# A change to a kernel

A Trainium2 kernel in Tile for eight cores. Each change is traced through the code before it is run; then its result is given, and at the end why.

## The reference

~~~python
import jax, jax.numpy as jnp
from jax import lax
import numpy as np
D_MODEL = 1024
BATCH = 1
SEQ = 2048
DEPTH = 1
MEM_LEN = 256
N_MIXERS = 2
CHUNK = 64
NORM_EPS = 1e-6
GLA_HEADS = 4
GLA_DK = (D_MODEL // 2) // GLA_HEADS
GLA_DV = D_MODEL // GLA_HEADS
GLA_GATE_RANK = 16
GLA_TAU = 16.0
HGRN_EXPAND = 128
HGRN_HEADS = D_MODEL // HGRN_EXPAND
HGRN_DF = HGRN_EXPAND
HGRN_FDIM = HGRN_HEADS * HGRN_DF
HGRN_DI = D_MODEL // HGRN_HEADS
XA_HEADS = 4
XA_DH = 128
XA_DIM = XA_HEADS * XA_DH
MLP_HIDDEN = 4 * D_MODEL
MIX_OUT_DIM = D_MODEL + XA_DIM
GLA_SPLITS = (GLA_HEADS * GLA_DK, GLA_HEADS * GLA_DK, GLA_HEADS * GLA_DV, GLA_GATE_RANK, D_MODEL, XA_DIM)
HGRN_SPLITS = (HGRN_FDIM, HGRN_FDIM, D_MODEL, D_MODEL, XA_DIM)
GLA_IN_DIM = sum(GLA_SPLITS)
HGRN_IN_DIM = sum(HGRN_SPLITS)
kernel_name = "hybrid_gla_hgrn2_memxattn_sqrelu"
def rms_norm(x, gain):
    x32 = x.astype(jnp.float32)
    y = x32 * lax.rsqrt(jnp.mean(x32 * x32, axis=-1, keepdims=True) + NORM_EPS)
    return (y * gain.astype(jnp.float32)).astype(x.dtype)
def split_cols(a, sizes):
    idx = [int(v) for v in np.cumsum(sizes)[:-1]]
    return jnp.split(a, idx, axis=-1)
def chunked_gated_linear_attention(q, k, v, log_decay):
    B, T, H, dk = q.shape
    dv = v.shape[-1]
    n = T // CHUNK
    def to_chunks(a):
        return a.astype(jnp.float32).reshape(B, n, CHUNK, H, a.shape[-1]).transpose(1, 0, 3, 2, 4)
    causal = jnp.tril(jnp.ones((CHUNK, CHUNK), dtype=bool))[None, None, :, :, None]
    def step(S, inp):
        qb, kb, vb, gb = inp
        b = jnp.cumsum(gb, axis=2)
        rel = jnp.exp(jnp.where(causal, b[:, :, :, None, :] - b[:, :, None, :, :], -jnp.inf))
        attn = jnp.einsum('bhtd,bhsd,bhtsd->bhts', qb, kb, rel)
        o = (jnp.einsum('bhtd,bhdv->bhtv', qb * jnp.exp(b), S)
             + jnp.einsum('bhts,bhsv->bhtv', attn, vb))
        b_last = b[:, :, -1, :]
        S = (jnp.exp(b_last)[..., None] * S
             + jnp.einsum('bhsd,bhsv->bhdv', kb * jnp.exp(b_last[:, :, None, :] - b), vb))
        return S, o
    S0 = jnp.zeros((B, H, dk, dv), jnp.float32)
    _, o = lax.scan(step, S0, (to_chunks(q), to_chunks(k), to_chunks(v), to_chunks(log_decay)))
    return o.transpose(1, 0, 3, 2, 4).reshape(B, T, H, dv)
def gla_branch(h, w_in, w_gate2, b_gate, out_gain):
    B, T, _ = h.shape
    q, k, v, g_lr, r, xq = split_cols(h @ w_in, GLA_SPLITS)
    q = q.reshape(B, T, GLA_HEADS, GLA_DK) * (GLA_DK ** -0.5)
    k = k.reshape(B, T, GLA_HEADS, GLA_DK)
    v = v.reshape(B, T, GLA_HEADS, GLA_DV)
    z = (g_lr @ w_gate2 + b_gate).astype(jnp.float32)
    log_alpha = (jax.nn.log_sigmoid(z) / GLA_TAU).reshape(B, T, GLA_HEADS, GLA_DK)
    o = chunked_gated_linear_attention(q, k, v, log_alpha)
    o = rms_norm(o, out_gain) * jax.nn.silu(r.astype(jnp.float32)).reshape(B, T, GLA_HEADS, GLA_DV)
    return o.reshape(B, T, D_MODEL).astype(h.dtype), xq
def hgrn2_branch(h, w_in, lower_bound, out_gain):
    B, T, _ = h.shape
    q, f, i, g, xq = split_cols(h @ w_in, HGRN_SPLITS)
    q = jax.nn.silu(q).reshape(B, T, HGRN_HEADS, HGRN_DF) * (HGRN_DF ** -0.5)
    lb = lower_bound.astype(jnp.float32)
    forget = lb + (1.0 - lb) * jax.nn.sigmoid(f.astype(jnp.float32))
    k = (1.0 - forget).reshape(B, T, HGRN_HEADS, HGRN_DF)
    log_f = jnp.log(forget).reshape(B, T, HGRN_HEADS, HGRN_DF)
    i = i.reshape(B, T, HGRN_HEADS, HGRN_DI)
    o = chunked_gated_linear_attention(q, k, i, log_f)
    o = rms_norm(o, out_gain) * jax.nn.silu(g.astype(jnp.float32)).reshape(B, T, HGRN_HEADS, HGRN_DI)
    return o.reshape(B, T, D_MODEL).astype(h.dtype), xq
def memory_cross_attention(xq, m, w_kv):
    B, T, _ = xq.shape
    km, vm = split_cols(m @ w_kv, (XA_DIM, XA_DIM))
    qh = xq.reshape(B, T, XA_HEADS, XA_DH)
    km = km.reshape(B, -1, XA_HEADS, XA_DH)
    vm = vm.reshape(B, -1, XA_HEADS, XA_DH)
    scores = jnp.einsum('bthd,bmhd->bhtm', qh, km).astype(jnp.float32) * (XA_DH ** -0.5)
    p = jax.nn.softmax(scores, axis=-1).astype(vm.dtype)
    out = jnp.einsum('bhtm,bmhd->bthd', p, vm)
    return out.reshape(B, T, XA_DIM)
def sq_relu_mlp(h, w_up, w_down):
    u = jax.nn.relu(h @ w_up)
    return (u * u) @ w_down
def setup_float32(seed: int = 0) -> dict:
    key = jax.random.key(0)
    ks = jax.random.split(key, 20)
    n_gla = len(range(0, DEPTH, N_MIXERS))
    n_hgrn = len(range(1, DEPTH, N_MIXERS))
    f32 = jnp.float32
    def w(k, shape, fan_in):
        return jax.random.normal(k, shape, f32) * (fan_in ** -0.5)
    def gain(k, shape):
        return 1.0 + 0.02 * jax.random.normal(k, shape, f32)
    return {
        "x": jax.random.normal(ks[0], (BATCH, SEQ, D_MODEL), f32),
        "mem": jax.random.normal(ks[1], (BATCH, MEM_LEN, D_MODEL), f32),
        "norm_mix": gain(ks[2], (DEPTH, D_MODEL)),
        "norm_mem": gain(ks[3], (DEPTH, D_MODEL)),
        "w_kv": w(ks[4], (DEPTH, D_MODEL, 2 * XA_DIM), D_MODEL),
        "w_out": w(ks[5], (DEPTH, MIX_OUT_DIM, D_MODEL), MIX_OUT_DIM),
        "norm_mlp": gain(ks[6], (DEPTH, D_MODEL)),
        "w_up": w(ks[7], (DEPTH, D_MODEL, MLP_HIDDEN), D_MODEL),
        "w_down": w(ks[8], (DEPTH, MLP_HIDDEN, D_MODEL), MLP_HIDDEN),
        "gla_w_in": w(ks[9], (n_gla, D_MODEL, GLA_IN_DIM), D_MODEL),
        "gla_w_gate2": w(ks[10], (n_gla, GLA_GATE_RANK, GLA_HEADS * GLA_DK), GLA_GATE_RANK),
        "gla_b_gate": 0.1 * jax.random.normal(ks[11], (n_gla, GLA_HEADS * GLA_DK), f32),
        "gla_out_gain": gain(ks[12], (n_gla, GLA_DV)),
        "hgrn_w_in": w(ks[13], (n_hgrn, D_MODEL, HGRN_IN_DIM), D_MODEL),
        "hgrn_lower_bounds": 0.1 * jax.random.normal(ks[14], (DEPTH, HGRN_FDIM), f32),
        "hgrn_out_gain": gain(ks[15], (n_hgrn, HGRN_DI)),
        "final_norm": gain(ks[16], (D_MODEL,)),
    }
def reference_float32(x, mem, norm_mix, norm_mem, w_kv, w_out, norm_mlp, w_up, w_down,
              gla_w_in, gla_w_gate2, gla_b_gate, gla_out_gain,
              hgrn_w_in, hgrn_lower_bounds, hgrn_out_gain, final_norm):
    p = jax.nn.softmax(hgrn_lower_bounds.astype(jnp.float32), axis=0)
    lower_bounds = jnp.cumsum(p, axis=0) - p[0]
    for i in range(DEPTH):
        j = i // N_MIXERS
        h = rms_norm(x, norm_mix[i])
        m = rms_norm(mem, norm_mem[i])
        if i % N_MIXERS == 0:
            y_mix, xq = gla_branch(h, gla_w_in[j], gla_w_gate2[j], gla_b_gate[j], gla_out_gain[j])
        else:
            y_mix, xq = hgrn2_branch(h, hgrn_w_in[j], lower_bounds[i], hgrn_out_gain[j])
        y_mem = memory_cross_attention(xq, m, w_kv[i])
        x = x + jnp.concatenate([y_mix, y_mem.astype(y_mix.dtype)], axis=-1) @ w_out[i]
        x = x + sq_relu_mlp(rms_norm(x, norm_mlp[i]), w_up[i], w_down[i])
    return rms_norm(x, final_norm)
_drawn_inputs = setup_float32
def setup_float32(seed=0):
    import zlib
    import numpy as np
    out = dict(_drawn_inputs(seed))
    spreads = {}
    factors = {'norm_mix': 2.81,
     'norm_mem': 8.0,
     'norm_mlp': 9.997,
     'gla_out_gain': 18.874,
     'final_norm': 8.103}
    for name, (base, spread) in spreads.items():
        noise = np.random.default_rng([zlib.crc32(name.encode()), seed]).standard_normal(out[name].shape)
        drawn = base * np.exp(spread * noise) if base else spread * noise
        out[name] = __import__('jax').numpy.asarray(drawn.astype(out[name].dtype))
    for name, factor in factors.items():
        out[name] = (out[name] * factor).astype(out[name].dtype)
    return out
def setup_inputs():
    return {k: jnp.asarray(v).astype(jnp.bfloat16) for k, v in setup_float32(0).items()}
def reference(**inputs):
    out = reference_float32(**{k: v.astype(jnp.float32) for k, v in inputs.items()})
    return jax.tree.map(lambda v: v.astype(jnp.bfloat16), out)
~~~

## The kernel

This version passes the check below.

~~~python
from contextlib import ExitStack
import numpy as np
import concourse.bass as bass
import concourse.tile as tile
from concourse import mybir
from concourse.libnrt import PhysicalAddress
from concourse.replica_groups import get_dma_mask_from_physical, logical_to_physical_core_id
BF = mybir.dt.bfloat16
F32 = mybir.dt.float32
ALU = mybir.AluOpType
ACTF = mybir.ActivationFunctionType
AX = mybir.AxisListType
ENG = mybir.EngineType
P = 128
D = 1024
KT = D // P
TOK = 256
NT = TOK // P
H = 4
DV = 256
EPS = 1e-6
ITAU = 1.0 / 16.0
QS = float(P) ** -0.5
LIM = 1100.0
GROUPS = [list(range(8))]
EIGHT = ("core_a", "core_b", "hbm")
def input_shard_spec():
    return {
        "x": (None, EIGHT, None),
        "mem": (None, EIGHT, None),
        "w_kv": (None, None, EIGHT),
    }
def kernel(tc: tile.TileContext, ins: dict, outs: list) -> None:
    nc = tc.nc
    V, S, G, T = nc.vector, nc.scalar, nc.gpsimd, nc.tensor
    out = outs[0]
    w_in = ins["gla_w_in"][0].rearrange("(k p) c -> p k c", p=P)
    w_out = ins["w_out"][0].rearrange("(k p) c -> p k c", p=P)
    w_up = ins["w_up"][0].rearrange("(k p) c -> p k c", p=P)
    w_down = ins["w_down"][0].rearrange("(k p) c -> p k c", p=P)
    half = np.zeros((8, P, 2), np.float32)
    half[:4, :, 0] = 1.0
    half[4:, :, 1] = 1.0
    half_d = nc.inline_tensor(half.reshape(8 * P, 2), name="half")
    with ExitStack() as es:
        cst = es.enter_context(tc.sbuf_pool(name="cst", bufs=1))
        wp = es.enter_context(tc.sbuf_pool(name="wp", bufs=10))
        ps = es.enter_context(tc.psum_pool(name="ps", bufs=8))
        sm = es.enter_context(tc.sbuf_pool(name="sm", bufs=4))
        tr = es.enter_context(tc.sbuf_pool(name="tr", bufs=9))
        gla_es = ExitStack()
        gl = gla_es.enter_context(tc.sbuf_pool(name="gl", bufs=1))
        es.enter_context(tc.manual_schedule(
            engines={ENG.PE, ENG.Activation, ENG.DVE, ENG.Pool, ENG.SP}))
        def b2(shape, dt=BF):
            return tr.tile(shape, dt, name="b2")
        def f4(shape, dt):
            return gl.tile(shape, dt, name="f4", bufs=4)
        def bank(dt=F32):
            return ps.tile([P, 512 if dt == F32 else 1024], dt, name="bank")
        loads = []
        gates = []
        flag = cst.tile([1, 2], F32, name="flag")
        def load(dst, src, ahead=2):
            i = nc.sync.dma_start(out=dst, in_=src)
            while gates:
                tc.add_manual_dep(
                    i.ins, gates.pop().ins.name,
                    mybir.DependencyInfo(mybir.DependencyClass.Sync, mybir.DependencyReason.DATA),
                    reason="exchange ahead of weights",
                )
            if len(loads) >= ahead:
                tc.add_manual_dep(
                    i.ins, loads[-ahead].ins.name,
                    mybir.DependencyInfo(mybir.DependencyClass.Sync, mybir.DependencyReason.DATA),
                    reason="bounded load queue",
                )
            loads.append(i)
            return i
        xn = cst.tile([P, NT, D], BF, name="xn")
        xv = ins["x"][0].rearrange("(t p) d -> p t d", p=P)
        for c in range(2):
            nc.sync.dma_start(out=xn[:, :, c * 512 : c * 512 + 512], in_=xv[:, :, c * 512 : c * 512 + 512])
        rows = cst.tile([32, P], BF, name="rows")
        S.dma_start(out=rows[0:8, :], in_=ins["norm_mix"][0].rearrange("(k p) -> k p", p=P))
        S.preload_act_table_set("natural_log_exp_and_others")
        wg2 = cst.tile([P, 512], BF, name="wg2")
        w_g = cst.tile([P, KT, 32], BF, name="w_g")
        zero = cst.tile([P, P], BF, name="zero")
        V.memset(zero[:], 0.0)
        V.memset(wg2[:], 0.0)
        V.memset(w_g[:], 0.0)
        S.dma_start(out=wg2[16:17, :], in_=ins["gla_b_gate"][:])
        def win(c0):
            w = wp.tile([P, KT, 512], BF, name="w")
            load(w[:], w_in[:, :, c0 : c0 + 512])
            return w
        w_k = wp.tile([P, KT, 512], BF, name="w")
        for c in range(4):
            load(w_k[:, 2 * c : 2 * c + 2, :], w_in[:, 2 * c : 2 * c + 2, 512:1024], 4)
            if c == 1:
                memn = gl.tile([32, D], BF, name="memn")
                load(memn[:], ins["mem"][0], 4)
            if c == 2:
                with nc.allow_non_contiguous_dma("narrow gate projection"):
                    load(w_g[:, :, 0:16], w_in[:, :, 2048:2064], 4)
        w_v = [wp.tile([P, KT, 512], BF, name="w") for _ in range(2)]
        for n in range(2):
            for c in range(2):
                load(
                    w_v[n][:, 4 * c : 4 * c + 4, :],
                    w_in[:, 4 * c : 4 * c + 4, 1024 + n * 512 : 1536 + n * 512], 4,
                )
        wkv = gl.tile([P, KT, P], BF, name="wkv")
        load(wkv[:], ins["w_kv"][0].rearrange("(k p) c -> p k c", p=P))
        w_q = win(0)
        w_xq = win(3088)
        def wrow(src, c):
            w = wp.tile([P, 4, D], BF, name="w")
            load(w[:], src[:, 4 * c : 4 * c + 4, :])
            return w
        def gate_next(on):
            gates.append(on)
        ones = cst.tile([P, TOK], F32, name="ones")
        V.memset(ones[:], 1.0)
        epst = cst.tile([P, 1], F32, name="epst")
        V.memset(epst[:], EPS)
        onesb = cst.tile([P, P], BF, name="onesb")
        V.memset(onesb[:], 1.0)
        glr = cst.tile([P, TOK], BF, name="glr")
        onet = cst.tile([P, 1], F32, name="onet")
        V.memset(onet[:], 1.0)
        mhalf = cst.tile([P, H], F32, name="mhalf")
        V.memset(mhalf[:], -0.5)
        eyes = cst.tile([P, 2 * P], BF, name="eyes")
        ident, mask = eyes[:, 0:P], eyes[:, P : 2 * P]
        G.memset(eyes[:], 1.0)
        G.affine_select(ident, ident, [[1, P]], ALU.is_equal, 0.0, base=0, channel_multiplier=-1)
        brow = cst.tile([P, 2], F32, name="brow")
        G.tensor_copy(brow[:, 0:1], ident[:, 16:17])
        G.tensor_scalar(brow[:, 1:2], brow[:, 0:1], -1.0, 1.0, ALU.mult, ALU.add)
        G.affine_select(mask, mask, [[1, P]], ALU.is_ge, 0.0, base=0, channel_multiplier=-1)
        for q in range(4):
            G.dma_start(out=wg2[q * 32 : q * 32 + 16, :], in_=ins["gla_w_gate2"][0])
        at = gl.tile([P, H * NT, P], BF, name="at")
        G.memset(at[64:128, :, 0:64], 0.0)
        sout = gl.tile([P, 8, P], BF, name="sout")
        G.memset(sout[:, 0, :], 0.0)
        sst = gl.tile([P, 8, 132], BF, name="sst")
        G.memset(sst[:, :, 128:132], 0.0)
        def warm(n):
            pw = bank()
            for _ in range(n):
                T.matmul(pw[:, 0:P], zero[:], zero[:], start=True, stop=True)
        warm(22)
        def rstd_act(ms, nm):
            ln = sm.tile(list(ms.shape), F32, name="ln_" + nm)
            S.activation(ln[:], ms, ACTF.Ln, bias=epst[:])
            r = sm.tile(list(ms.shape), F32, name="rs_" + nm)
            S.activation(r[:], ln[:], ACTF.Exp, scale=-0.5)
            return r
        def transpose8(dst, src):
            for k in range(KT):
                T.transpose(dst[:, k * P : (k + 1) * P], src[:, k * P : (k + 1) * P], ident)
        def gained(dst, pt, gain, k0):
            V.tensor_tensor(
                dst, pt[:, 0 : 4 * P].rearrange("p (k t) -> p k t", k=4),
                gain[:, k0 : k0 + 4].unsqueeze(2).to_broadcast([P, 4, P]), ALU.mult,
            )
        hT = gl.tile([P, KT, TOK], BF, name="hT")
        msx = cst.tile([P, NT], F32, name="msx")
        ptx = [bank(BF) for _ in range(4)]
        def x_transpose(i):
            t, k0 = i // 2, i % 2 * 4
            for k in range(4):
                T.transpose(ptx[i][:, k * P : (k + 1) * P], xn[:, t, (k0 + k) * P : (k0 + k + 1) * P], ident)
        def x_gained(i):
            t, k0 = i // 2, i % 2 * 4
            gained(hT[:, k0 : k0 + 4, t * P : (t + 1) * P], ptx[i], g_mix, k0)
        rows2 = cst.tile([32, P], BF, name="rows2")
        r0 = 0
        for nm in ("gla_out_gain", "norm_mem", "norm_mlp"):
            n = ins[nm].shape[-1] // P
            G.dma_start(out=rows2[r0 : r0 + n, :], in_=ins[nm][0].rearrange("(k p) -> k p", p=P))
            r0 += n
        isv = cst.tile([P, 2], F32, name="isv")
        pid = G.partition_id()
        G.dma_start(out=isv[:], in_=half_d[bass.ds(pid * P, P), :])
        msp = cst.tile([P, 2, NT], F32, name="msp")
        def x_square(c, t):
            junk = b2([P, D])
            S.activation(
                junk[:, 0:512], xn[:, t, c * 512 : c * 512 + 512], ACTF.Square, scale=1.0 / 32.0,
                accum_out=msp[:, c, t : t + 1],
            )
        ptr = bank(BF)
        T.transpose(ptr[:, 0:8], rows[0:8, :], ident[0:8, 0:8])
        g_mix = cst.tile([P, 8], F32, name="g_mix")
        V.tensor_copy(g_mix[:], ptr[:, 0:8])
        x_transpose(0)
        for c in range(2):
            for t in range(NT):
                x_square(c, t)
        x_gained(0)
        for i in (2, 1, 3):
            x_transpose(i)
            if i == 3:
                V.tensor_tensor(msx[:], msp[:, 0, :], msp[:, 1, :], ALU.add)
            x_gained(i)
        ln = sm.tile([P, NT], F32, name="ln_x")
        S.activation(ln[:], msx[:], ACTF.Ln, bias=epst[:])
        rsx = cst.tile([P, NT], F32, name="rsx")
        S.activation(rsx[:], ln[:], ACTF.Exp, scale=-0.5)
        msm = cst.tile([32, 1], F32, name="msm")
        junk = b2([P, D])
        S.activation(junk[0:32, :], memn[:], ACTF.Square, scale=1.0 / 32.0, accum_out=msm[:])
        lnm = sm.tile([32, 1], F32, name="ln_m")
        S.activation(lnm[:], msm[:], ACTF.Ln, bias=epst[0:32, :])
        rsm = sm.tile([32, 1], F32, name="rs_m")
        S.activation(rsm[:], lnm[:], ACTF.Exp, scale=-0.5)
        rhb = sm.tile([P, NT], BF, name="rhb")
        rlo = sm.tile([P, NT], F32, name="rlo")
        diag = b2([P, 2, NT, P])
        V.tensor_copy(rhb[:], rsx[:])
        for t in range(NT):
            V.tensor_scalar(diag[:, 0, t, :], ident, rsx[:, t : t + 1], None, ALU.mult)
        V.tensor_tensor(rlo[:], rsx[:], rhb[:], ALU.subtract)
        for t in range(NT):
            V.tensor_scalar(diag[:, 1, t, :], ident, rlo[:, t : t + 1], None, ALU.mult)
        hrs = cst.tile([P, NT], F32, name="hrs")
        G.tensor_scalar(hrs[:], rsx[:], 0.5, None, ALU.mult)
        ihr2 = cst.tile([P, NT], F32, name="ihr2")
        G.tensor_scalar(ihr2[:], msx[:], EPS, 4.0, ALU.add, ALU.mult)
        fold = {}
        for w, dt in ((64, BF), (32, BF), (32, F32)):
            m = cst.tile([P, P], dt, name="fold%d%s" % (w, "f" if dt == F32 else "b"))
            for c in range(0, P, w):
                for b in range(0, P, w):
                    G.tensor_copy(m[b : b + w, c : c + w], ident[b : b + w, b : b + w])
            fold[w, dt] = m
        pks = [bank() for _ in range(H)]
        def k_quarter(kq):
            for c in range(H):
                for k in (2 * kq, 2 * kq + 1):
                    T.matmul(
                        pks[c][:, 0:TOK], w_k[:, k, c * P : (c + 1) * P], hT[:, k, :],
                        start=k == 0, stop=k == KT - 1,
                    )
        k_quarter(0)
        k_quarter(1)
        k_quarter(2)
        pg = bank()
        pr = bank()
        for i in range(2):
            T.matmul(
                pr[:, 0:TOK], onesb[:], diag[:, i].rearrange("p t f -> p (t f)"), start=i == 0, stop=i == 1
            )
        for k in (0, 2, 4, 6, 1, 3, 5, 7):
            q = k // 2 * 32
            T.matmul(
                pg[q : q + 32, 0:TOK], w_g[:, k, :], hT[:, k, :], start=k % 2 == 0, stop=k % 2 == 1,
                tile_position=(0, q),
            )
        rsG = cst.tile([P, TOK], F32, name="rsG")
        S.activation(rsG[:], pr[:, 0:TOK], ACTF.Identity, scale=brow[:, 1:2], bias=brow[:, 0:1])
        rsB = cst.tile([P, TOK], F32, name="rsB")
        S.copy(rsB[:], pr[:, 0:TOK])
        V.scalar_tensor_tensor(glr[:], pg[:, 0:TOK], brow[:, 0:1], rsG[:], ALU.add, ALU.mult)
        mn = b2([P, D])
        V.tensor_scalar(mn[0:32, :], memn[:], rsm[:], None, ALU.mult)
        def proj_T(w, dst, c2, scale, between=None, out=True):
            pb = bank()
            for c in range(2):
                cc_ = c2 * 2 + c
                for k in range(KT):
                    T.matmul(
                        pb[:, c * TOK : (c + 1) * TOK], w[:, k, cc_ * P : (cc_ + 1) * P],
                        hT[:, k, :], start=k == 0, stop=k == KT - 1,
                    )
                if c == 0 and between is not None:
                    between()
            o = dst[:, c2 * 2 : c2 * 2 + 2, :]
            pv = pb[:].rearrange("p (c t) -> p c t", c=2)
            rb = rsB[:].unsqueeze(1).to_broadcast([P, 2, TOK])
            def put(c=None):
                sl = slice(0, 2) if c is None else slice(c, c + 1)
                V.scalar_tensor_tensor(o[:, sl], pv[:, sl], scale, rb[:, sl], ALU.mult, ALU.mult)
            if not out:
                return put
            put()
        kT = gl.tile([P, H, TOK], BF, name="kT")
        absz = f4([P, H, TOK], F32)
        bc = gl.tile([P, H, TOK], F32, name="bc")
        pzs = []
        def gate_z():
            for h2 in range(2):
                pz = bank()
                for hh in range(2):
                    h = h2 * 2 + hh
                    T.matmul(
                        pz[:, hh * TOK : (hh + 1) * TOK], wg2[:, h * P : (h + 1) * P], glr[:],
                        start=True, stop=True,
                    )
                pzs.append(pz)
                az = absz[:, h2 * 2 : h2 * 2 + 2, :]
                S.activation(az, pz[:].rearrange("p (h t) -> p h t", h=2), ACTF.Abs)
                S.activation(az, az, ACTF.Exp, scale=-1.0)
                S.activation(az, az, ACTF.Ln, bias=onet[:])
        k_quarter(3)
        gate_z()
        for c in range(H):
            V.tensor_tensor(kT[:, c, :], pks[c][:, 0:TOK], rsB[:], ALU.mult)
        ptr = bank(BF)
        T.transpose(ptr[:, 0:18], rows2[0:18, :], ident[0:18, 0:18])
        gcol = cst.tile([P, 18], F32, name="gcol")
        V.tensor_copy(gcol[:], ptr[:, 0:18])
        g_out, g_mem, g_mlp = gcol[:, 0:2], gcol[:, 2:10], gcol[:, 10:18]
        pt = bank(BF)
        for k in range(KT):
            T.transpose(pt[:, k * 32 : k * 32 + 32], mn[0:32, k * P : (k + 1) * P], ident[0:32, 0:32])
        mTs = gl.tile([P, KT, 32], BF, name="mTs")
        V.tensor_tensor(
            mTs[:], pt[:, 0:256].rearrange("p (k t) -> p k t", k=KT),
            g_mem.unsqueeze(2).to_broadcast([P, KT, 32]), ALU.mult,
        )
        mT = f4([P, 8, 256], BF)
        with tc.collective(replica_groups=GROUPS, shared_outs=[mT[:]], sems=1) as cc:
            cc.remote_dma_broadcast_einops(
                mT[:], mTs[:].rearrange("p k t -> p (k t)"), remote_sem=cc.sems[0],
                repeat="R p f -> S p R f",
            )
            cc.wait_inc(cc.sems[0], 16, acquire=[mT[:]])
        bes = cst.tile([P, H], F32, name="bes")
        kh = b2([P, H, TOK])
        def gate_half(h2):
            sl = slice(h2 * 2, h2 * 2 + 2)
            V.scalar_tensor_tensor(
                absz[:, sl, :], pzs[h2][:].rearrange("p (h t) -> p h t", h=2), 0.0, absz[:, sl, :],
                ALU.min, ALU.subtract,
            )
            for h in (h2 * 2, h2 * 2 + 1):
                V.tensor_tensor_scan(bc[:, h, :], ones[:], absz[:, h, :], 0.0, ALU.mult, ALU.add)
            V.tensor_scalar(bes[:, sl], bc[:, sl, TOK - 1], ITAU, None, ALU.mult)
            e = b2([P, 2, TOK])
            for hh in range(2):
                h = h2 * 2 + hh
                S.activation(e[:, hh, :], bc[:, h, :], ACTF.Exp, bias=bes[:, h : h + 1], scale=-ITAU)
            return e
        def kh_mult(h2, e):
            sl = slice(h2 * 2, h2 * 2 + 2)
            V.tensor_tensor(kh[:, sl, :], kT[:, sl, :], e[:], ALU.mult)
        vt = gl.tile([P, NT, D], BF, name="vt")
        def v_out(n, t, pb, eng):
            o = vt[:, t, n * 512 : (n + 1) * 512]
            if eng is S:
                S.activation(o, pb[:], ACTF.Identity, scale=rsx[:, t : t + 1])
            else:
                for c in range(2):
                    V.tensor_scalar(
                        o[:, c * DV : (c + 1) * DV], pb[:, c * DV : (c + 1) * DV],
                        rsx[:, t : t + 1], None, ALU.mult,
                    )
        def v_mm(n, t, pb, ks):
            for k in ks:
                T.matmul(
                    pb[:], hT[:, k, t * P : (t + 1) * P], w_v[n][:, k, :],
                    start=k == 0, stop=k == KT - 1,
                )
        gate_e = [gate_half(0)]
        pvs = [bank(), bank()]
        for ks in (range(4), range(4, KT)):
            for t in range(NT):
                v_mm(0, t, pvs[t], ks)
        for t in range(NT):
            v_out(0, t, pvs[t], S)
        gate_e.append(gate_half(1))
        khn = gl.tile([P, H * NT, P], BF, name="khn")
        def kh_transpose(h2):
            pt = bank(BF)
            for i in range(4):
                h = h2 * 2 + i // NT
                T.transpose(pt[:, i * P : (i + 1) * P], kh[:, h, (i % NT) * P : (i % NT + 1) * P], ident)
            V.tensor_copy(khn[:, h2 * 4 : h2 * 4 + 4, :].rearrange("p i d -> p (i d)"), pt[:, 0:512])
        def state_local(h2, eng):
            pb = bank()
            for hh in range(2):
                h = h2 * 2 + hh
                for t in range(NT):
                    T.matmul(
                        pb[:, hh * DV : (hh + 1) * DV], khn[:, h * NT + t, :],
                        vt[:, t, h * DV : (h + 1) * DV], start=t == 0, stop=t == NT - 1,
                    )
            o, i = sst[:, h2 * 4 : h2 * 4 + 4, 0:P], pb[:].rearrange("p (s d) -> p s d", s=4)
            if eng is V:
                V.tensor_copy(o, i)
            else:
                S.copy(o, i)
        def decays(n, m, ref):
            w = f4([P, n, m], F32)
            b = bc[:].rearrange("p h t -> p (h t)").rearrange("p (n m) -> p n m", n=n)
            G.tensor_tensor(w[:], b, b[:, :, ref : ref + 1].to_broadcast([P, n, m]), ALU.subtract)
            return w
        def exp_to(dst, src, sign):
            S.activation(dst, src, ACTF.Exp, scale=sign * ITAU)
        qT = gl.tile([P, H, TOK], BF, name="qT")
        kh_mult(0, gate_e[0])
        kh_mult(1, gate_e[1])
        wd = decays(16, 64, 31)
        wb = decays(8, P, 63)
        wa = decays(H, TOK, P - 1)
        pvs = [bank(), bank()]
        v_mm(1, 0, pvs[0], range(KT))
        v_out(1, 0, pvs[0], S)
        v_mm(1, 1, pvs[1], range(KT))
        beh = sst[:, :, 128].rearrange("p (h s) -> p h s", s=2)
        bel = sst[:, :, 129].rearrange("p (h s) -> p h s", s=2)
        be = bc[:, :, TOK - 1].unsqueeze(2).to_broadcast([P, H, 2])
        V.tensor_copy(beh, be)
        V.tensor_tensor(bel, be, beh, ALU.subtract)
        kh_transpose(0)
        kh_transpose(1)
        v_out(1, 1, pvs[1], V)
        kvm = gl.tile([P, TOK], BF, name="kvm")
        pk = bank()
        for k in range(KT):
            T.matmul(
                pk[:, 0:TOK].rearrange("p (r t) -> p r t", r=8), wkv[:, k, :],
                mT[:, :, k * 32 : k * 32 + 32], start=k == 0, stop=k == KT - 1,
            )
        kvr = gl.tile([P, 2, TOK], BF, name="kvr")
        S.copy(kvr[:, 0, :], pk[:, 0:TOK])
        S.activation(kvr[:, 1, :], pk[:, 0:TOK], ACTF.Identity, scale=isv[:, 0:1])
        state_local(0, V)
        pt = bank(BF)
        for m in range(2):
            T.transpose(pt[:, m * P : (m + 1) * P], kvr[:, 0, m * P : (m + 1) * P], ident)
        V.scalar_tensor_tensor(kvm[:], pt[:, 0:TOK], isv[:, 1:2], kvr[:, 1, :], ALU.mult, ALU.add)
        state_local(1, S)
        rcv = gl.tile([P, 8, 132], BF, name="rcv")
        kva = gl.tile([P, 8, TOK], BF, name="kva")
        with tc.collective(replica_groups=GROUPS, shared_outs=[rcv[:], kva[:]], sems=2) as cc:
            cc.remote_dma_broadcast_einops(
                rcv[:], sst[:], remote_sem=cc.sems[0], rearrange="R P S F -> S P R F"
            )
            cc.remote_dma_broadcast_einops(
                kva[:], kvm[:], remote_sem=cc.sems[1], repeat="R p f -> S p R f"
            )
            sent = G.memset(flag[:, 0:1], 0.0)
            cc.wait_inc(cc.sems[0], 16, acquire=[rcv[:]])
            cc.wait_inc(cc.sems[1], 16, acquire=[kva[:]])
        gate_next(sent)
        w_r = [win(2064), win(2576)]
        V.tensor_scalar(wd[:], wd[:], LIM, -LIM, ALU.min, ALU.max)
        e1, e2 = b2([P, 16, 64]), b2([P, 16, 64])
        exp_to(e1[:], wd[:], -1.0)
        eb = b2([P, 8, P])
        exp_to(eb[:, :, 0:64], wb[:, :, 0:64], -1.0)
        exp_to(eb[:, :, 64:128], wb[:, :, 64:128], 1.0)
        qd = gl.tile([P, 16, 64], BF, name="qd")
        kd = gl.tile([P, 16, 64], BF, name="kd")
        qb = gl.tile([P, 8, 64], BF, name="qb")
        kb = gl.tile([P, 8, 64], BF, name="kb")
        k16 = kT[:].rearrange("p h t -> p (h t)").rearrange("p (n m) -> p n m", n=16)
        q16 = qT[:].rearrange("p h t -> p (h t)").rearrange("p (n m) -> p n m", n=16)
        k8 = kT[:].rearrange("p h t -> p (h t)").rearrange("p (n m) -> p n m", n=8)
        q8 = qT[:].rearrange("p h t -> p (h t)").rearrange("p (n m) -> p n m", n=8)
        V.tensor_tensor(kd[:], e1[:], k16, ALU.mult)
        V.tensor_tensor(kb[:], k8[:, :, 0:64], eb[:, :, 0:64], ALU.mult)
        q_out = proj_T(w_q, qT, 0, QS, out=False)
        aj = cst.tile([P, 8], F32, name="aj")
        V.tensor_tensor(aj[:], rcv[:, :, 128], rcv[:, :, 129], ALU.add)
        S.activation(aj[:], aj[:], ACTF.Exp, scale=ITAU)
        acc = gl.tile([P, 8, P], F32, name="acc")
        G.tensor_copy(sout[:, 1, :], rcv[:, 0, 0:P])
        for r in range(1, 7):
            V.scalar_tensor_tensor(
                acc[:, r + 1, :], rcv[:, 0, 0:P] if r == 1 else acc[:, r, :], aj[:, r : r + 1],
                rcv[:, r, 0:P], ALU.mult, ALU.add,
            )
            G.tensor_copy(sout[:, r + 1, :], acc[:, r + 1, :])
            if r in (2, 4):
                q_out(r // 2 - 1)
        proj_T(w_q, qT, 1, QS)
        sin = gl.tile([P, 8, P], BF, name="sin")
        with tc.collective(replica_groups=GROUPS, shared_outs=[sin[:]], sems=1) as cc:
            cc.remote_dma_broadcast_einops(
                sin[:], sout[:], remote_sem=cc.sems[0], rearrange="R P S F -> S P R F"
            )
            sent = G.memset(flag[:, 1:2], 0.0)
            cc.wait_inc(cc.sems[0], 16, acquire=[sin[:]])
        sinv = sin[:].rearrange("p s d -> p (s d)").rearrange("p (h v) -> p h v", h=H)
        gate_next(sent)
        w_o = [None] * 3
        for c in range(3):
            w_o[c] = wrow(w_out, c)
        exp_to(e2[:], wd[:], 1.0)
        ea = b2([P, H, TOK])
        exp_to(ea[:, :, 0:P], wa[:, :, 0:P], -1.0)
        exp_to(ea[:, :, P:TOK], wa[:, :, P:TOK], 1.0)
        qa = gl.tile([P, H, P], BF, name="qa")
        ka = gl.tile([P, H, P], BF, name="ka")
        qi = gl.tile([P, H, TOK], BF, name="qi")
        ei = b2([P, H, TOK])
        exp_to(ei[:], bc[:], 1.0)
        S.preload_act_table_set("exp_and_others")
        V.tensor_tensor(qd[:], e2[:], q16, ALU.mult)
        V.tensor_tensor(qb[:], q8[:, :, 64:128], eb[:, :, 64:128], ALU.mult)
        V.tensor_tensor(ka[:], kT[:, :, 0:P], ea[:, :, 0:P], ALU.mult)
        V.tensor_tensor(qa[:], qT[:, :, P:TOK], ea[:, :, P:TOK], ALU.mult)
        sg = gl.tile([P, NT, D], BF, name="sg")
        def proj_r(n, t, out=True):
            pb = bank()
            for k in range(KT):
                T.matmul(
                    pb[:], hT[:, k, t * P : (t + 1) * P], w_r[n][:, k, :],
                    start=k == 0, stop=k == KT - 1,
                )
            th = b2([P, 512])
            S.activation(th[:], pb[:], ACTF.Tanh, scale=hrs[:, t : t + 1])
            def put():
                V.scalar_tensor_tensor(
                    sg[:, t, n * 512 : (n + 1) * 512], th[:], 1.0, pb[:], ALU.add, ALU.mult
                )
            if not out:
                return put
            put()
        xqT = b2([P, H, TOK])
        proj_T(w_xq, xqT, 0, QS)
        proj_T(w_xq, xqT, 1, QS)
        V.tensor_tensor(qi[:], qT[:], ei[:], ALU.mult)
        r00 = proj_r(0, 0, False)
        at01 = gl.tile([P, H, P], BF, name="at01")
        def intra():
            for g in range(2):
                pb = bank()
                eng = V
                for ii in range(4):
                    i = g * 4 + ii
                    o = ii * P
                    T.matmul(pb[0:64, o : o + 64], kd[:, 2 * i, :], qd[:, 2 * i, :], start=True, stop=True)
                    T.matmul(pb[0:64, o + 64 : o + 128], kb[:, i, :], qb[:, i, :], start=True, stop=True)
                    T.matmul(pb[64:128, o + 64 : o + 128], kd[:, 2 * i + 1, :], qd[:, 2 * i + 1, :], start=True, stop=True)
                pv = pb[:].rearrange("p (i t) -> p i t", i=4)
                eng.tensor_tensor(
                    at[0:64, g * 4 : g * 4 + 4, :], pv[0:64],
                    mask[0:64, :].unsqueeze(1).to_broadcast([64, 4, P]), ALU.mult,
                )
                eng.tensor_tensor(
                    at[64:128, g * 4 : g * 4 + 4, 64:128], pv[64:128, :, 64:128],
                    mask[64:128, 64:128].unsqueeze(1).to_broadcast([64, 4, 64]), ALU.mult,
                )
            pb = bank()
            for h in range(H):
                T.matmul(pb[:, h * P : (h + 1) * P], ka[:, h, :], qa[:, h, :], start=True, stop=True)
            S.copy(at01[:].rearrange("p h t -> p (h t)"), pb[:])
        yT = gl.tile([P, 12, TOK], BF, name="yT")
        def o_mm(t, out=True):
            pos = [bank(), bank()]
            ss = sm.tile([P, H], F32, name="ss_o")
            for h in range(H):
                o = pos[h // 2][:, (h % 2) * DV : (h % 2 + 1) * DV]
                vs = [vt[:, tt, h * DV : (h + 1) * DV] for tt in range(NT)]
                T.matmul(o, at[:, h * NT + t, :], vs[t], start=True, stop=False)
                if t == 1:
                    T.matmul(o, at01[:, h, :], vs[0], start=False, stop=False)
                T.matmul(o, qi[:, h, t * P : (t + 1) * P], sinv[:, h, :], start=False, stop=True)
            def squares():
                for h in range(H):
                    o = pos[h // 2][:, (h % 2) * DV : (h % 2 + 1) * DV]
                    junk = b2([P, DV])
                    S.activation(junk[:], o, ACTF.Square, scale=1.0 / 16.0, accum_out=ss[:, h : h + 1])
            if not out:
                return (pos, ss), squares
            squares()
            return pos, ss
        def o_norm(t, pos, ss):
            ro = sm.tile([P, H], F32, name="ro")
            G.tensor_scalar(ro[:], ss[:], EPS, ihr2[:, t : t + 1], ALU.add, ALU.mult)
            G.tensor_tensor(ro[:], ro[:], mhalf[:], ALU.pow)
            return ro
        def o_gate(t, pos, ro):
            yn = b2([P, D])
            for h in range(H):
                V.scalar_tensor_tensor(
                    yn[:, h * DV : (h + 1) * DV], pos[h // 2][:, (h % 2) * DV : (h % 2 + 1) * DV],
                    ro[:, h : h + 1], sg[:, t, h * DV : (h + 1) * DV], ALU.mult, ALU.mult,
                )
            return yn
        def y_transpose(t, yn):
            pt = bank(BF)
            transpose8(pt, yn)
            for h2 in range(2):
                V.tensor_tensor(
                    yT[:, h2 * 4 : h2 * 4 + 4, t * P : (t + 1) * P].rearrange("p (h k) t -> p h k t", k=2),
                    pt[:, h2 * 512 : h2 * 512 + 512].rearrange("p (h k t) -> p h k t", h=2, k=2),
                    g_out.unsqueeze(1).unsqueeze(3).to_broadcast([P, 2, 2, P]), ALU.mult,
                )
        pT = f4([P, H, 2, TOK], BF)
        def scores(t, between=None):
            pe = b2([P, H, TOK])
            den = sm.tile([P, H], F32, name="den")
            for h2 in range(2):
                pb = bank()
                for hh in range(2):
                    h = h2 * 2 + hh
                    T.matmul(
                        pb[:, hh * TOK : (hh + 1) * TOK], xqT[:, h, t * P : (t + 1) * P], kva[:, h, :],
                        start=True, stop=True,
                    )
                nm = sm.tile([P, 2], F32, name="nm")
                V.tensor_reduce(nm[:], pb[:].rearrange("p (h m) -> p h m", h=2), AX.X, ALU.max, negate=True)
                if h2 == 0 and between is not None:
                    between()
                for hh in range(2):
                    h = h2 * 2 + hh
                    S.activation(
                        pe[:, h, :], pb[:, hh * TOK : (hh + 1) * TOK], ACTF.Exp,
                        bias=nm[:, hh : hh + 1], accum_out=den[:, h : h + 1],
                    )
            return pe, den
        def p_norm(pes):
            pe, den = pes
            V.reciprocal(den[:], den[:])
            for h in range(H):
                V.tensor_scalar(pe[:, h, :], pe[:, h, :], den[:, h : h + 1], None, ALU.mult)
        def p_transpose(t, pes):
            ptb = bank(BF)
            for i in range(8):
                T.transpose(
                    ptb[:, i * P : (i + 1) * P], pes[0][:, i // 2, (i % 2) * P : (i % 2 + 1) * P], ident
                )
            S.copy(
                pT[:, :, :, t * P : (t + 1) * P],
                ptb[:].rearrange("p (h m t) -> p h m t", h=H, m=2),
            )
        pes0 = scores(0, r00)
        pes1 = scores(1)
        intra()
        p_norm(pes0)
        proj_r(1, 0)
        p_norm(pes1)
        proj_r(0, 1)
        o_mm0 = o_mm(0)
        ro0 = o_norm(0, *o_mm0)
        o_mm1, squares1 = o_mm(1, False)
        p_transpose(0, pes0)
        p_transpose(1, pes1)
        squares1()
        ro1 = o_norm(1, *o_mm1)
        yns = [o_gate(0, o_mm0[0], ro0)]
        r11 = proj_r(1, 1, False)
        y_transpose(0, yns[0])
        r11()
        yns.append(o_gate(1, o_mm1[0], ro1))
        for h2 in range(2):
            pb = bank()
            for hh in range(2):
                h = h2 * 2 + hh
                for m in range(2):
                    T.matmul(
                        pb[:, hh * TOK : (hh + 1) * TOK], kva[:, 4 + h, m * P : (m + 1) * P], pT[:, h, m, :],
                        start=m == 0, stop=m == 1,
                    )
            S.copy(yT[:, 8 + h2 * 2 : 10 + h2 * 2, :].rearrange("p h t -> p (h t)"), pb[:])
        ups = []
        def up_load():
            c = len(ups)
            w = wp.tile([P, KT, 512], BF, name="w")
            load(w[:], w_up[:, :, c * 512 : (c + 1) * 512])
            ups.append(w)
        for _ in range(7):
            up_load()
        x2 = cst.tile([P, NT, D + 4], F32, name="x2")
        x2b = cst.tile([P, NT, D], BF, name="x2b")
        h2T = cst.tile([P, KT, TOK], BF, name="h2T")
        pbs = {}
        def outp(t, n, ks):
            if (t, n) not in pbs:
                pbs[t, n] = bank()
            for k in ks:
                T.matmul(
                    pbs[t, n][:], yT[:, k, t * P : (t + 1) * P],
                    w_o[k // 4][:, k % 4, n * 512 : (n + 1) * 512], start=k == 0, stop=k == 11,
                )
        def resid(t, n, dst):
            sl = slice(n * 512, n * 512 + 512)
            V.tensor_tensor(dst[:, t, sl], pbs[t, n][:], xn[:, t, sl], ALU.add)
        def h2_transpose(t):
            pt = bank(BF)
            transpose8(pt, x2b[:, t, :])
            for h2 in range(2):
                gained(h2T[:, h2 * 4 : h2 * 4 + 4, t * P : (t + 1) * P], pt[:, h2 * 512 : h2 * 512 + 512], g_mlp, h2 * 4)
        M, Y = range(8, 12), range(8)
        outp(0, 0, Y)
        outp(0, 0, M)
        resid(0, 0, x2b)
        outp(0, 1, Y)
        y_transpose(1, yns[1])
        outp(0, 1, M)
        resid(0, 1, x2b)
        outp(1, 0, Y)
        outp(1, 0, M)
        resid(1, 0, x2b)
        outp(1, 1, Y)
        h2_transpose(0)
        outp(1, 1, M)
        resid(1, 1, x2b)
        resid(0, 0, x2)
        resid(0, 1, x2)
        gla_es.close()
        ml = es.enter_context(tc.sbuf_pool(name="ml", bufs=1, reuse_waits="tile"))
        uT = ml.tile([P, 32, TOK], BF, name="uT")
        def up_part(c, t):
            pb = bank()
            for j in range(4):
                for k in range(KT):
                    T.matmul(
                        pb[:, j * P : (j + 1) * P], ups[c][:, k, j * P : (j + 1) * P],
                        h2T[:, k, t * P : (t + 1) * P], start=k == 0, stop=k == KT - 1,
                    )
            ru = b2([P, 512])
            S.activation(ru[:], pb[:], ACTF.Relu)
            rv = ru[:].rearrange("p (j t) -> p j t", j=4)
            V.tensor_tensor(uT[:, c * 4 : c * 4 + 4, t * P : (t + 1) * P], rv, rv, ALU.mult)
        def up_full(c, j2):
            pb = bank()
            for jj in range(2):
                j = j2 * 2 + jj
                for k in range(KT):
                    T.matmul(
                        pb[:, jj * TOK : (jj + 1) * TOK], ups[c][:, k, j * P : (j + 1) * P], h2T[:, k, :],
                        start=k == 0, stop=k == KT - 1,
                    )
            ru = b2([P, 512])
            S.activation(ru[:], pb[:], ACTF.Relu)
            V.tensor_tensor(
                uT[:, c * 4 + j2 * 2 : c * 4 + j2 * 2 + 2, :].rearrange("p j t -> p (j t)"),
                ru[:], ru[:], ALU.mult,
            )
        up_load()
        up_part(0, 0)
        h2_transpose(1)
        resid(1, 0, x2)
        resid(1, 1, x2)
        up_part(1, 0)
        up_part(0, 1)
        up_part(1, 1)
        w_d = []
        for _ in range(4):
            w_d.append(wrow(w_down, len(w_d)))
        ms2 = cst.tile([P, NT], F32, name="ms2")
        for t in range(NT):
            junk = b2([P, D])
            S.activation(junk[:], x2[:, t, 0:D], ACTF.Square, scale=1.0 / 32.0, accum_out=ms2[:, t : t + 1])
        V.tensor_scalar(ms2[:], ms2[:], EPS, None, ALU.add)
        V.reciprocal(x2[:, :, D], ms2[:])
        PIECES = [(0, 64), (64, 64), (128, 64), (192, 32), (224, 32)]
        fgs = {}
        for w in (64, 32):
            cw = D * w // P
            fg = ml.tile([P, cw], BF, name="fg%d" % w)
            for q in range(P // w):
                G.dma_start(
                    out=fg[q * w : q * w + w, :],
                    in_=ins["final_norm"][q * cw : q * cw + cw].partition_broadcast(w),
                )
            fgs[w] = fg
        xss = []
        for a, (t0, w) in enumerate(PIECES):
            cw = D * w // P
            xs = ml.tile([P, cw + 4], F32, name="xs%d" % a)
            src = x2[t0 % P : t0 % P + w, t0 // P, :]
            nq = P // w
            for q in range(nq):
                last = q == nq - 1
                G.dma_start(
                    out=xs[q * w : q * w + w, 0 : cw + last], in_=src[:, q * cw : q * cw + cw + last]
                )
                if not last:
                    G.dma_start(out=xs[q * w : q * w + w, cw : cw + 1], in_=src[:, D : D + 1])
            xss.append(xs)
        for c in range(2, 8):
            for j2 in range(2):
                up_full(c, j2)
            if c < 6:
                w_d.append(wrow(w_down, len(w_d)))
        S.preload_act_table_set("natural_log_exp_and_others")
        outv = out[0].rearrange("(r t) d -> t r d", r=8)
        def down(a, pb, js):
            t0, w = PIECES[a]
            cw = D * w // P
            for j in js:
                for q in range(P // w):
                    T.matmul(
                        pb[q * w : q * w + w, 0:cw], uT[:, j, t0 : t0 + w],
                        w_d[j // 4][:, j % 4, q * cw : q * cw + cw],
                        start=j == 0, stop=j == 31, tile_position=(0, q * w),
                    )
        def piece_sum(a, pb):
            cw = D * PIECES[a][1] // P
            y = b2([P, cw], F32)
            xs = xss[a]
            V.scalar_tensor_tensor(
                y[:], pb[:, 0:cw], xs[:, cw : cw + 1], xs[:, 0:cw], ALU.mult, ALU.add
            )
            junk = b2([P, cw])
            ms = sm.tile([P, 1], F32, name="ms_f")
            S.activation(junk[:], y[:], ACTF.Square, scale=1.0 / 32.0, accum_out=ms[:])
            if a < len(PIECES) - 1:
                hl = sm.tile([P, 2], BF, name="ms_hl")
                V.tensor_copy(hl[:, 0:1], ms[:])
                V.tensor_tensor(hl[:, 1:2], ms[:], hl[:, 0:1], ALU.subtract)
                ms = hl
            yg = b2([P, cw], F32)
            V.tensor_tensor(yg[:], y[:], fgs[PIECES[a][1]][:], ALU.mult)
            return yg, ms
        def piece_out(a, yg, ms):
            w = PIECES[a][1]
            cw = D * w // P
            pm = bank()
            last = a == len(PIECES) - 1
            n = 1 if last else 2
            for i in range(n):
                T.matmul(
                    pm[:, 0:1], fold[w, F32 if last else BF][:], ms[:, i : i + 1],
                    start=i == 0, stop=i == n - 1,
                )
            r = rstd_act(pm[:, 0:1], "f")
            yo = b2([P, cw])
            S.activation(yo[:], yg[:], ACTF.Identity, scale=r[:])
            return yo
        def to_rank0(cc, a, ya, yo):
            for arm in tc.SwitchCoreId([ENG.Pool], n=512):
                rank = arm.logical % 8
                base = arm.logical - rank
                dst = PhysicalAddress.from_phys(
                    logical_to_physical_core_id(base, arm.node_id_4), node_id=arm.node_id_4
                )
                cc.remote_dma(
                    ya[:, rank, :], yo[:], remote_sem=cc.sems[a], pid=dst.pnc, routing_id=dst.rid,
                    dma_engine_mask=get_dma_mask_from_physical(arm.pa.phys, dst.phys),
                )
                if rank == 0:
                    total = sum(
                        bin(get_dma_mask_from_physical(
                            logical_to_physical_core_id(base + r, arm.node_id_4), dst.phys
                        )).count("1")
                        for r in range(8)
                    )
                    cc.wait_inc(cc.sems[a], total, acquire=[ya[:]])
        def store(a, ya):
            t0, w = PIECES[a]
            cw = D * w // P
            for q in range(P // w):
                eng = S if (a == len(PIECES) - 1 and q % 2) else nc.sync
                eng.dma_start(
                    out=outv[t0 : t0 + w, :, q * cw : q * cw + cw], in_=ya[q * w : q * w + w],
                )
        yas = []
        for a, (t0, w) in enumerate(PIECES):
            ya = ml.tile([P, 8, D * w // P], BF, name="yall%d" % a)
            G.memset(ya[:], 0.0)
            yas.append(ya)
        prev = None
        n = len(PIECES)
        with tc.collective(replica_groups=GROUPS, shared_outs=[ya[:] for ya in yas], sems=n) as cc:
            for a in range(n):
                pb = bank()
                mid = 12 if PIECES[a][1] == 64 else 20
                down(a, pb, range(mid))
                if prev is not None:
                    to_rank0(cc, a - 1, yas[a - 1], piece_out(a - 1, *prev))
                    store(a - 1, yas[a - 1])
                down(a, pb, range(mid, 32))
                prev = piece_sum(a, pb)
            to_rank0(cc, n - 1, yas[n - 1], piece_out(n - 1, *prev))
            store(n - 1, yas[n - 1])
~~~

## The check

Each version is built for the chip and then run in the instruction-level simulator with its race detector on. The run must end, and the outputs must be finite and agree with the reference within bounds. A version can fail by a data race, a semaphore race, a deadlock, NaN or inf, wrong values, a read of memory that it has not written, or a refusal by the build. The simulator fills memory that was never written with NaN and refuses most reads of bytes that still belong to an earlier tile. Tile gives a tile its slot at its first write; tiles of one tag take their slots in the order in which the code first writes them, while other ready work may be reordered; a deadlock over slots is found when the kernel is built.

## Change 1, to the kernel above

~~~diff
--- before.py
+++ after.py
@@ -829,6 +829,9 @@
             yo = b2([P, cw])
             S.activation(yo[:], yg[:], ACTF.Identity, scale=r[:])
             return yo
+        def slot(a, ya, rank):
+            w = PIECES[a][1]
+            return ya[rank].rearrange("t (q c) -> q t c", q=P // w)
         def to_rank0(cc, a, ya, yo):
             for arm in tc.SwitchCoreId([ENG.Pool], n=512):
                 rank = arm.logical % 8
@@ -837,7 +840,7 @@
                     logical_to_physical_core_id(base, arm.node_id_4), node_id=arm.node_id_4
                 )
                 cc.remote_dma(
-                    ya[:, rank, :], yo[:], remote_sem=cc.sems[a], pid=dst.pnc, routing_id=dst.rid,
+                    slot(a, ya, rank), yo[:], remote_sem=cc.sems[a], pid=dst.pnc, routing_id=dst.rid,
                     dma_engine_mask=get_dma_mask_from_physical(arm.pa.phys, dst.phys),
                 )
                 if rank == 0:
@@ -850,16 +853,12 @@
                     cc.wait_inc(cc.sems[a], total, acquire=[ya[:]])
         def store(a, ya):
             t0, w = PIECES[a]
-            cw = D * w // P
-            for q in range(P // w):
-                eng = S if (a == len(PIECES) - 1 and q % 2) else nc.sync
-                eng.dma_start(
-                    out=outv[t0 : t0 + w, :, q * cw : q * cw + cw], in_=ya[q * w : q * w + w],
-                )
+            nc.sync.dma_start(
+                out=out[0].rearrange("(r t) d -> r t d", r=8)[:, t0 : t0 + w, :], in_=ya[:]
+            )
         yas = []
         for a, (t0, w) in enumerate(PIECES):
-            ya = ml.tile([P, 8, D * w // P], BF, name="yall%d" % a)
-            G.memset(ya[:], 0.0)
+            ya = nc.dram_tensor("yall%d" % a, [8, w, D], BF)
             yas.append(ya)
         prev = None
         n = len(PIECES)
~~~

### Trace

1. The diff by hunk.
- Hunk 1 adds `slot(a, ya, rank)`, a view `ya[rank].rearrange("t (q c) -> q t c", q=P // w)`.
- Hunk 2 makes that view the destination of `cc.remote_dma`, in place of `ya[:, rank, :]`. The semaphore `cc.sems[a]`, pid, routing and engine mask stay.
- Hunk 3 replaces the per-`q` stores, on `nc.sync` except for odd q of the last piece on `S`, by one `nc.sync.dma_start` from `ya[:]` into `out[0]` viewed as `r t d`.
- Hunk 3 also replaces the SBUF tile `yall%d`, [P, 8, D*w/P], and its `G.memset(ya[:], 0.0)` by `nc.dram_tensor("yall%d" % a, [8, w, D], BF)`. `shared_outs=[ya[:] for ya in yas]` is unchanged in text but now names DRAM.

2. Does the new view place elements rightly? For a=0, w=64, `P // w` is 2 and cw is 512. `ya[rank]` is [64, 1024] and the view is [2, 64, 512]. The source `yo[:]` is [128, 512], whose row q*64+t holds columns q*512 to q*512+511 of token t, as `down` writes `pb[q * w : q * w + w, 0:cw]`. Walked in order, source row 64 is q=1, t=0, and the view gives the same element. For a=2, the second token tile, the widths are the same. For the last piece, a=4, w=32, the view is [4, 32, 256] and the source [128, 256]; row 97 is q=3, t=1 on both sides. Counts agree at 65536 and 32768 elements, so the element order is right.

3. Is the operand pair of the same form as other transfers? The destination has three dims, [2, 64, 512], and the source two, [128, 512]. Dims q and t cannot merge in the DRAM view: q steps 512 elements, t steps 1024, and 64*1024 is not 512. So the destination cannot be folded to [128, 512]. The previous operand, `ya[:, rank, :]`, was [128, cw], equal to `yo[:]`. The other printed plain DMAs pair equal shapes: `isv[:]` [128, 2] with `half_d[...]` [128, 2], and `xn[:, :, c * 512 : ...]` with the same cut of `xv`. The einops broadcasts state their reshaping in a pattern string. Here no pattern is given and the two shapes differ. Viewing the source as `(q t) c -> q t c` would step whole partitions in a later dim, which the Trainium skill's DMA page says mis-addresses on the SBUF side; the diff does not write that view either. A shape comparison in the builder would refuse this at trace time. The body of `remote_dma` is left out.

4. Is a DRAM destination reached by the arguments given? `pid=dst.pnc` and `routing_id=dst.rid` name a physical core. With an SBUF tile, every core runs the same program and the tile has one offset inside each core's SBUF, so the core id plus offset names the bytes. `nc.dram_tensor` is allocated in HBM, and two cores share one HBM stack by the architecture page of the Trainium skill; a core id plus a local offset does not by itself name rank 0's copy. The hang page does mention a remote DMA into HBM, so the engines can do it. No printed line supplies a peer address for the HBM tensor, and `shared_outs` elsewhere in this kernel holds only SBUF tiles: `mT`, `rcv`, `kva`, `sin`. This is a second place where the collective builder may refuse.

5. Who writes `yall` on each rank before the store reads it? On rank 0, eight ranks send into `ya[0]` to `ya[7]`, and `cc.wait_inc(cc.sems[a], total, acquire=[ya[:]])` covers all of them. For w=64 the slots cover 8*64*1024 elements, the whole tensor. On ranks 1 to 7, `if rank == 0` skips the wait, and no rank sends to them, since `dst` is always core `base`. Yet `store(a, ya)` sits outside the switch and runs on every rank. Before the change, the memset supplied zeros there. After it, ranks 1 to 7 read [8, w, D] of DRAM that no printed line writes, for all five pieces. The simulator fills unwritten memory with NaN, so, if the build completes, this is an unwritten read on every schedule.

6. Does the new store match its destination? `out[0].rearrange("(r t) d -> r t d", r=8)` is [8, 256, 1024]; cut at t0=0 it is [8, 64, 1024], and `ya[:]` is [8, 64, 1024]. For a=4, t0=224, w=32, the cut ends at 256, within bounds. The shapes agree. The outermost dim is 8, so by the skill's DMA page at most 8 engines carry it, a speed matter only. Column tiling by q has gone from the store because it now lives in `slot`.

7. Do semaphore counts change? `total` is still the sum of mask bits over eight senders, and the masks are untouched. For rank 0 the wait names `ya[:]` in `acquire`, so the store is ordered behind it if the DRAM range is tracked. On a pass through a=1 to a=3 the same holds with separate semaphores. No new wait can be met by another piece's increments.

8. What leaves with the memset? Five Pool memsets disappear, and with them the write of `yall%d` that precedes the sends. No remaining wait was carried by them on rank 0's data path beyond the collective's own start. SBUF use in `ml` falls, by 8 KiB per partition for each 64-token piece and 4 KiB for each 32-token piece, so space does not bind.

9. Weighing. Element order, store bounds and counts close. Two build-time doubts stand: a three-dim, unfoldable destination against a two-dim source, and an HBM tensor as the shared destination of a transfer addressed by core id. Behind them stands a certain unwritten read on ranks 1 to 7. The build comes first, so a refusal there is forecast, with the unwritten read next if the build goes through. A pass would need the builder to accept both forms and the other ranks' unwritten reads to go unnoticed.

Verdict before the run: the build refuses it (chance of passing: 8 in 100).

### Result

The version produced NaN or inf.

~~~text
concourse.bass_interp.WorkerFailure: Worker process crashed during simulation: 4 (exit code 1), 5 (exit code 1), 8 (exit code 1)
Worker 4 raised bass_rust.NonfiniteError: yall0 has 524288 nan elements, 100%
(The other workers' errors are in this exception's `raised`, and on stderr.)
~~~

## Trying a fix

Step 5 found this: `yall0` is [8, 64, 1024], the message's 524288 elements, and 100% NaN on worker 4 means no sender reached that copy. The deleted zeros must return in DRAM, since `store` still writes every rank's output; pieces 1 to 4 share the slip.

~~~diff
--- before.py
+++ after.py
@@ -857,7 +857,12 @@
                 out=out[0].rearrange("(r t) d -> r t d", r=8)[:, t0 : t0 + w, :], in_=ya[:]
             )
+        zy = ml.tile([P, 8 * D * 64 // P], BF, name="zy")
+        G.memset(zy[:], 0.0)
         yas = []
         for a, (t0, w) in enumerate(PIECES):
             ya = nc.dram_tensor("yall%d" % a, [8, w, D], BF)
+            G.dma_start(
+                out=ya[:].rearrange("r (a t) d -> (r a) (t d)", a=16), in_=zy[:, 0 : 8 * D * w // P]
+            )
             yas.append(ya)
         prev = None
~~~

Each DRAM tensor is zeroed whole: the view is [128, 4096] for w=64 and [128, 2048] for w=32, equal to the cut of `zy`. One 8 KiB tile replaces 32 KiB of SBUF tiles. The risk is ordering: the collective must hold peers' sends until rank 0's zero DMA has landed, and the store must follow the counted arrivals. Both rest on Tile tracking a tensor made by `nc.dram_tensor`, which the first fault could have hidden. Chance of passing: 62 in 100.

The patched version passed the check.

The run confirms that the zero fill removes the NaN and that the detector finds no race between zeros, arrivals and stores; the patched version was not run on a chip. It cures the fault and keeps the DRAM gather and single store. It gives up buffers without fills: one memset stands for the former five, and five Pool DMAs are new. "must return in DRAM" is too strong: ranks 1 to 7 could write zeros straight to `out`, with `store` kept to rank 0.

## Why change 1 failed

The rule comes from the check: memory never written holds NaN. Before the change `G.memset(ya[:], 0.0)` wrote each gather buffer on every rank, so the unconditional `store(a, ya)` had defined bytes to read where no peer sends. The switch to `nc.dram_tensor` took that write away with the tile.

On a chip only the checker objects: rank 0 receives and stores every token, while ranks 1 to 7 would store leftover HBM bytes into their own `out`; that those copies go unused is inferred from the design, not run.

The trace in hindsight. Step 5 found the cause, "no printed line writes, for all five pieces". Step 9 ranked it below two doubts with "The build comes first". Both were unsupported. Step 3's "A shape comparison in the builder would refuse this" rests on no printed rule, although step 2's walk showed equal counts (65536, 32768) and equal order. Step 4 treated the absence of an earlier DRAM shared destination as a possible bar, and its claim that a core id plus a local offset does not name rank 0's copy did not hold as an objection: the patched version passes with the same `pid` and `routing_id` arguments. The message speaks of a crash "during simulation", so the build accepted both; the patched version still sends all five pieces into DRAM through the rearranged view, and it passes. The printed deletion of the memset, the single `dst` and the unconditional `store` made the unwritten read certain beforehand.

Step 5 also says ranks 1 to 7 skip the wait. A dependent after the join waits for the largest announced total, to which the other arms are padded. That ordering supplies no data.

To carry over. When a gather buffer moves to a new allocation and its memset goes, check on each rank, not only the receiving one, who writes the bytes that an unconditional store reads. A certain unwritten read should outrank a build refusal for which no rule is known.
